# A change to a kernel

A Trainium2 kernel in Tile. Each change is traced through the code before it is run; then its result is given, and at the end why.

## The inputs

From the reference program:

~~~python
D_MODEL = 1024
BATCH = 1
SEQ = 512
DEPTH = 2
GRID_W = 64
CTX_LEN = 256
HEAD_DIM = 64
ROPE_BASE = 10000.0
EPS = 1e-6
NEG_INF = -1e30
Q_BLOCK = 128
MLA_HEADS = 8
MLA_NOPE = 64
MLA_ROPE = 32
MLA_V = 64
MLA_Q_RANK = 256
MLA_KV_RANK = 128
MLA_IN = MLA_Q_RANK + MLA_KV_RANK + MLA_ROPE
NA_HEADS = 8
NA_KR_MAX = 8
NA_KC = 16
NA_CB = 16
NA_KB = 2 * NA_KC
SWA_HEADS = 16
SWA_KV_HEADS = 2
SWA_WINDOW = 128
SWA_BLOCK = 128
D_FF = (-(-8 * D_MODEL // 3) + 255) // 256 * 256
EVEN_IN = MLA_IN + 3 * NA_HEADS * HEAD_DIM
EVEN_OUT = MLA_HEADS * MLA_V + NA_HEADS * HEAD_DIM
ODD_IN = (SWA_HEADS + 2 * SWA_KV_HEADS) * HEAD_DIM
ODD_OUT = SWA_HEADS * HEAD_DIM
N_EVEN = (DEPTH + 1) // 2
N_ODD = DEPTH // 2
kernel_name = 'hybrid_mla_natten_swa_dit'
_drawn_inputs = setup_inputs
def setup_inputs(seed: int = 0) -> dict:
    key = jax.random.key(seed)
    ks = jax.random.split(key, 20)
    nrm = jax.random.normal
    f32 = jnp.float32
    return {
        'x': nrm(ks[0], (BATCH, SEQ, D_MODEL), f32),
        'c': nrm(ks[1], (BATCH, D_MODEL), f32),
        'ctx': nrm(ks[2], (BATCH, CTX_LEN, D_MODEL), f32),
        'c_ctx': nrm(ks[3], (D_MODEL,), f32),
        'mod_w': nrm(ks[4], (DEPTH, D_MODEL, 6 * D_MODEL), f32) * (0.5 * D_MODEL ** -0.5),
        'mod_b': nrm(ks[5], (DEPTH, 6 * D_MODEL), f32) * 0.02,
        'even_w_in': nrm(ks[6], (N_EVEN, D_MODEL, EVEN_IN), f32) * D_MODEL ** -0.5,
        'mla_q_norm': 1.0 + 0.02 * nrm(ks[7], (N_EVEN, MLA_Q_RANK), f32),
        'mla_kv_norm': 1.0 + 0.02 * nrm(ks[8], (N_EVEN, MLA_KV_RANK), f32),
        'mla_w_q_up': nrm(ks[9], (N_EVEN, MLA_Q_RANK, MLA_HEADS * (MLA_NOPE + MLA_ROPE)), f32) * MLA_Q_RANK ** -0.5,
        'mla_w_uk': nrm(ks[10], (N_EVEN, MLA_HEADS, MLA_KV_RANK, MLA_NOPE), f32) * MLA_NOPE ** -0.5,
        'mla_w_uv': nrm(ks[11], (N_EVEN, MLA_HEADS, MLA_KV_RANK, MLA_V), f32) * MLA_KV_RANK ** -0.5,
        'na_rel_bias': 0.2 * nrm(ks[12], (N_EVEN, NA_HEADS, 2 * NA_KR_MAX - 1, 2 * NA_KC - 1), f32),
        'even_w_out': nrm(ks[13], (N_EVEN, EVEN_OUT, D_MODEL), f32) * EVEN_OUT ** -0.5,
        'odd_w_in': nrm(ks[14], (N_ODD, D_MODEL, ODD_IN), f32) * D_MODEL ** -0.5,
        'swa_sinks': nrm(ks[15], (N_ODD, SWA_HEADS), f32),
        'odd_w_out': nrm(ks[16], (N_ODD, ODD_OUT, D_MODEL), f32) * ODD_OUT ** -0.5,
        'ffn_w_gate_up': nrm(ks[17], (DEPTH, D_MODEL, 2 * D_FF), f32) * D_MODEL ** -0.5,
        'ffn_w_down': nrm(ks[18], (DEPTH, D_FF, D_MODEL), f32) * D_FF ** -0.5,
        'final_norm': 1.0 + 0.02 * nrm(ks[19], (D_MODEL,), f32),
    }
def setup_inputs(seed=0):
    import zlib
    import numpy as np
    out = dict(_drawn_inputs(seed))
    spreads = {}
    factors = {'mla_q_norm': 8.0,
     'mla_kv_norm': 8.0,
     'na_rel_bias': 8.0,
     'swa_sinks': 28.791,
     'final_norm': 8.108}
    for name, (base, spread) in spreads.items():
        noise = np.random.default_rng([zlib.crc32(name.encode()), seed]).standard_normal(out[name].shape)
        drawn = base * np.exp(spread * noise) if base else spread * noise
        out[name] = jnp.asarray(drawn.astype(out[name].dtype))
    for name, factor in factors.items():
        out[name] = (out[name] * factor).astype(out[name].dtype)
    return out
~~~

## The kernel

This version passes the check below. Parts that the changes do not touch are left out, as marked.

~~~python
from collections import deque
from contextlib import ExitStack, contextmanager
import numpy as np
import concourse.bass as bass
from concourse import mybir
from concourse._compat import with_exitstack
F32 = mybir.dt.float32
F32R = mybir.dt.float32r
AF = mybir.ActivationFunctionType
ALU = mybir.AluOpType
AX = mybir.AxisListType
P = 128
D = 1024
KT = D // P
NL = 512
NX = 256
NT = NL + NX
GW = 64
CB = 16
NBLK = 4
EPS = 1e-6
BIG = -1e30
NFF = 22
CHUNKS = ((0, 6), (6, 6), (12, 5), (17, 5))
MLA_SCALE = 96.0 ** -0.5
LOWEST = -3.0e38
LATS = slice(0, NL)
CTXS = slice(NL, NT)
BUFS = dict(b=27, part=4, st=12, wr=3, wh=3, wl=3, p=5, ph=4, pl=4, sm=12, nb=3)
PBUFS = dict(s=3, t=2, o=1, d=2)
LAG = 1
L3 = 50
SCHED = dict(schedule_with_timeline_sim=True)
TURN = ("t", "ttd", "ttd")
LOWER = 50
HB = 0
HF = 0
BG = ((0.5, 1, 0.5, 0.5, 0), 4, (4, 0), (0, 0))
STEPS = ((3, 5, 4, 5), 2, 2)
HALVES = (slice(0, 256), slice(256, 512))
SWAP8 = [(i // 16) * 16 + (i % 16 + 8) % 16 for i in range(32)]
SWAP16 = [(i + 16) % 32 for i in range(32)]
def span(n):
    return max(0, n - 1), min(NBLK, n + 2)
@with_exitstack
def hybrid_kernel(ctx: ExitStack, tc, I, out):
    nc = tc.nc
    sb = ctx.enter_context(tc.tile_pool(name="sb", bufs=1))
    ps = ctx.enter_context(tc.tile_pool(name="ps", bufs=1, space=bass.MemoryType.PSUM))
    dr = ctx.enter_context(tc.tile_pool(name="dr", bufs=1, space=bass.MemoryType.DRAM))
    count = [0]
    def T(tag, shape, dt=F32):
        count[0] += 1
        return sb.tile(shape, dt, tag=tag, name=f"{tag}_{count[0]}", bufs=BUFS.get(tag, 1))
    def B(dt=F32, tag="b"):
        return T(tag, [P, NT], dt)
    def PS(tag):
        count[0] += 1
        return ps.tile([P, 512], F32, tag=tag, name=f"ps{tag}_{count[0]}", bufs=PBUFS[tag])
    ring = [0]
    def PG():
        ring[0] += 1
        return PS("stsdtsd"[ring[0] % 7])
    def dma(o, i):
        return nc.sync.dma_start(f(o), f(i))
    V, S, G, PE = nc.vector, nc.scalar, nc.gpsimd, nc.tensor
    def f(ap):
        return ap.bitcast(F32) if ap.dtype == F32R else ap
    def const(name, shape, dt=F32):
        t = T(name if dt is F32 else "nb", shape, F32)
        dma(t, I[name])
        if dt is F32:
            return t
        r = T(name + "_r", shape, dt)
        S.copy(r, t)
        return r
# ... lines 77 to 79 left out
    X = [B() for _ in range(KT)]
# ... lines 81 to 84 left out
    ident = f(ident_r)
# ... lines 86 to 89 left out
    zeros = T("zeros", [P, 1])
# ... lines 91 to 93 left out
    MOD = {}
    dense = [True]
    def mod_tile(l, comp, m, vecs):
        at, ts, one = l * 48 + comp * 8 + m, {}, float(comp in (1, 4))
        for v in vecs:
# ... lines 99 to 131 left out
    def all_mods():
        for comp in (2, 4, 3, 5):
            for m in range(KT):
                yield from mod_tile(0, comp, m, (0, 1))
        for comp in (1, 0):
            for m in range(KT):
                yield from mod_tile(1, comp, m, (0, 1))
        for comp in (2, 4, 3, 5):
            for m in range(KT):
                yield from mod_tile(1, comp, m, (0,))
    mods = all_mods()
    def bg(n=1):
        for _ in range(n):
            next(mods, None)
    def mod(*which):
        while which not in MOD:
            bg()
        return MOD[which]
    def load_w(src, kt, m, eng=None):
        r = T("wr", [P, kt * m])
        dma(r, src)
        h = T("wh", [P, kt, m], F32R)
        hf = h.rearrange("p k m -> p (k m)")
        S.copy(hf, r)
        lo = T("wl", [P, kt, m], F32R)
        (eng or V).tensor_tensor(lo.rearrange("p k m -> p (k m)"), r, f(hf), op=ALU.subtract)
        return h, lo
    def mm3(outs, w, mov, first=True, last=True):
        wh, wl = w
        n = len(mov)
        for o, c in outs:
            for k, (mh, ml) in enumerate(mov):
                PE.matmul(o, wh[:, k], mh[:, c], start=first and k == 0, stop=False)
                PE.matmul(o, wh[:, k], ml[:, c], start=False, stop=False)
                PE.matmul(o, wl[:, k], mh[:, c], start=False, stop=last and k == n - 1)
    def banks(cols, get, rows=P):
        return [(get()[:rows, : c.stop - c.start], c) for c in cols]
    def PQ():
        return PS("d")
    outs = [0, None]
    def PO():
        if PBUFS["o"] > 1:
            return PS("o")[:, :NX]
        outs[0] += 1
        return outs[1][:, HALVES[outs[0] % 2]]
    def split(src, eng=None, dst=None):
        p, n = src.shape
        h, lo = dst or (B(F32R), B(F32R))
        S.copy(h[:p, :n], src)
        (eng or V).tensor_tensor(lo[:p, :n], src, f(h[:p, :n]), op=ALU.subtract)
        return h, lo
    def square_sum(acc, src, c, tag="p"):
        n = c.stop - c.start
        t = B(tag=tag)
        S.activation(t[:, :n], src[:, c], AF.Square)
        if acc is None:
            return t
        V.tensor_tensor(acc[:, :n], acc[:, :n], t[:, :n], op=ALU.add)
        return acc
# ... lines 191 to 206 left out
    def rms(srcs, c, r, get=PQ, tag="p"):
        acc = None
        for s in srcs:
            acc = square_sum(acc, s, c, tag)
        rstd(acc, P * len(srcs), c, r, get, tag)
    def modulate(dst, src, k, r, l, comp, v, c):
        t = B(tag="p")
        h, lo = dst
        sc, sh = mod(l, comp + 1, v, k), mod(l, comp, v, k)
        V.scalar_tensor_tensor(t[:, c], src[:, c], sc, r[:, c], op0=ALU.mult, op1=ALU.mult)
        S.activation(h[:, c], t[:, c], AF.Identity, bias=sh, scale=1.0)
        V.scalar_tensor_tensor(lo[:, c], t[:, c], sh, f(h[:, c]), op0=ALU.add, op1=ALU.subtract)
    class Norm:
        def __init__(self, src, use):
            self.src, self.use, self.acc, self.r = src, use, None, None
        def add(self, k, c):
            self.acc = square_sum(self.acc if k else None, self.src[k], c)
        def rest(self, acc, c, v):
            self.r = self.r or B()
            rstd(acc, D, c, self.r, PG)
            yield
            for k in range(KT):
                self.use(k, self.r, c, v)
                yield
    def modulated(src, l, comp):
        res = []
        def use(k, r, c, v):
            if k == len(res):
                res.append((B(F32R), B(F32R)))
            modulate(res[k], src[k], k, r, l, comp, v, c)
        return Norm(src, use), res
    def rope(dst, src, tabs, swap, scale=1.0, tag="b"):
        p = src.shape[0]
        x, y = B(tag=tag), B(tag=tag)
        S.activation(x[:p, LATS], src, AF.Copy, scale=scale)
        V.stream_shuffle(y[:p, LATS], x[:p, LATS], mask=swap)
        G.tensor_tensor(x[:p, LATS], x[:p, LATS], tabs[:p, 0, :], op=ALU.mult)
        G.tensor_tensor(y[:p, LATS], y[:p, LATS], tabs[:p, 1, :], op=ALU.mult)
        G.tensor_tensor(dst, x[:p, LATS], y[:p, LATS], op=ALU.add)
    def put_v(v, kt, src):
        n = src.shape[1]
        d = v[:, kt * P : (kt + n) * P].rearrange("p (t x) -> p t x", x=P)
        S.copy(d[:, :, :64], src)
        V.tensor_tensor(d[:, :, 64:], src, f(d[:, :, :64]), op=ALU.subtract)
    def finish_pair(po, dn, nq):
        rc, hl = T("sm", [P, 6, 2]), T("sm", [P, 6, 4], F32R)
        h, lo = (hl.rearrange("p q (s x) -> p q s x", x=2)[:, :nq, :, x] for x in range(2))
        V.reciprocal(rc[:, :nq], dn[:, :nq])
        V.tensor_copy(h, rc[:, :nq])
        V.tensor_tensor(lo, rc[:, :nq], f(h), op=ALU.subtract)
        rows = B(F32R, "p")
        for q0, n in ((0, 4), (4, 2))[: 1 if nq == 4 else 2]:
            c = slice(q0 * P, (q0 + n) * P)
            d = PS("t")
            for i in range(n):
                PE.matmul(d[:4, i * P : (i + 1) * P], hl[:, q0 + i, :], ident_r, start=True, stop=True)
            S.copy(rows[:4, c], d[:4, : n * P])
            d = PS("t")
            PE.matmul(d[:, : n * P], sel, rows[:4, c], start=True, stop=True)
            V.tensor_tensor(po[:, c], po[:, c], d[:, : n * P], op=ALU.mult)
    turns, phase = [0], [0]
    def turned(blocks):
        n = len(blocks) * P
        turns[0] += 1
        o = PS(TURN[phase[0]][turns[0] % len(TURN[phase[0]])])
        for i, b in enumerate(blocks):
            PE.transpose(o[:, i * P : (i + 1) * P], b, ident)
        h, lo = T("ph", [P, 512], F32R), T("pl", [P, 512], F32R)
        S.copy(h[:, :n], o[:, :n])
        V.tensor_tensor(lo[:, :n], o[:, :n], f(h[:, :n]), op=ALU.subtract)
        return h, lo
    def weighted(o, v, ps_qk, qtiles):
        kts = sorted({kt for _, kt in ps_qk}, key=lambda kt: (kt < 4, kt))
        qtiles = list(qtiles)
        units, cur = [], []
        for kt in kts:
            qs = [q for q in qtiles if (q, kt) in ps_qk]
            if len(cur) + len(qs) > 4:
                units.append(cur)
                cur = []
            cur += [(kt, q) for q in qs]
        units.append(cur)
        for u in units:
            h, lo = turned([ps_qk[q, kt] for kt, q in u])
            i = 0
            while i < len(u):
                kt = u[i][0]
                n = sum(1 for x in u if x[0] == kt)
                c = slice((u[i][1] - qtiles[0]) * P, (u[i][1] - qtiles[0] + n) * P)
                w = v[:, kt * P : (kt + 1) * P]
                PE.matmul(o[:, c], w, h[:, i * P : (i + n) * P], start=kt == kts[0], stop=False)
                PE.matmul(o[:, c], w, lo[:, i * P : (i + n) * P], start=False, stop=kt == kts[-1])
                i += n
    def gather_out(side, o, dst):
        n = dst.shape[1]
        t = T("pl", [P, 512])
        a, b = 64 * side, 64 - 64 * side
        S.copy(t[a : a + 64, :n], o[b : b + 64, :n])
        V.tensor_tensor(dst[a : a + 64], o[a : a + 64, :n], t[a : a + 64, :n], op=ALU.add)
    def exps(p, c, nm, dn):
        S.activation(p[:, c], p[:, c], AF.Exp, bias=nm, scale=-1.0, accum_out=dn)
    def take(p, c, s, bias, start, nm):
        V.tensor_tensor_reduce(out=p[:, c], in0=s, in1=bias, op0=ALU.add, op1=ALU.min, scale=-1.0, scalar=start,
                               accum_out=nm)
    def latent_job(qs, side, scores, v, reach, bias, start, dn, mx, dst):
        sc = PS("s")
        for i, n in enumerate(qs):
            scores(sc[:, i * NX : (i + 1) * NX], n, CTXS)
        blocks = {}
        for i, n in enumerate(qs):
            a, z = reach(n)
            w = (z - a) * P
            s = PS("s")[:, :w]
            scores(s, n, slice(a * P, z * P))
            p = B(tag="p")
            take(p, slice(w, w + NX), sc[:, i * NX : (i + 1) * NX], zeros.to_broadcast([P, NX]), start, mx(n))
            take(p, slice(0, w), s, bias(n), mx(n), mx(n))
            exps(p, slice(0, w + NX), mx(n), dn(n))
            for j, kt in enumerate([*range(a, z), 4, 5]):
                blocks[n, kt] = p[:, j * P : (j + 1) * P]
        yield
        o = PO()
        weighted(o, v, blocks, qs)
        gather_out(side, o, dst)
    def context_job(side, scores, v, dn, mx, dst):
        sc = PS("s")
        p = B(tag="p")
        blocks = {}
        for i in range(2):
            c = slice(i * NX, (i + 1) * NX)
            scores(sc[:, c], 4 + i, CTXS)
            take(p, c, sc[:, c], zeros.to_broadcast([P, NX]), -LOWEST, mx(4 + i))
            exps(p, c, mx(4 + i), dn(4 + i))
            for j in range(2):
                blocks[i, 4 + j] = p[:, i * NX + j * P : i * NX + (j + 1) * P]
        yield
        o = PO()
        weighted(o, v, blocks, [0, 1])
        gather_out(side, o, dst)
    def head(side, scores, v, reach, bias, start, sums, mins, po, ctx_q, then=None):
        def dn(q):
            return sums[:, q, side : side + 1]
        def mx(q):
            return mins[:, q, side : side + 1]
        def last(job):
            yield from job
            if then:
                beside(then)
        if ctx_q:
            yield context_job(side, scores, v, dn, mx, po[:, CTXS])
        for half in range(2):
            qs = (2 * half, 2 * half + 1)
            job = latent_job(qs, side, scores, v, reach, bias, start, dn, mx, po[:, HALVES[half]])
            yield last(job) if half else job
    @contextmanager
    def shifted(by):
        tc.cur_priority += by
        yield
        tc.cur_priority -= by
    side_work, lower = deque(), [LOWER]
    def step(n=1):
        for _ in range(n):
            while side_work:
                try:
                    with shifted(lower[0]):
                        next(side_work[0])
                    break
                except StopIteration:
                    side_work.popleft()
    def drain(gen=None):
        while side_work and (gen is None or gen in side_work):
            step()
    rate, len_jobs = [(0, 0)], [1]
    def attend(jobs, lag=LAG):
        todo_j = deque()
        outs[1] = PS("o") if PBUFS["o"] == 1 else None
        for j in jobs:
            with shifted(HF):
                next(j)
            todo_j.append(j)
            n, units = rate[0]
            bg(int(len_jobs[0] * units) - int((len_jobs[0] - 1) * units))
            len_jobs[0] += 1
            step(n - n // 2)
            if len(todo_j) > lag:
                with shifted(HB):
                    next(todo_j.popleft(), None)
            step(n // 2)
        for j in todo_j:
            next(j, None)
    def new_q():
        return [T("st", [P, NT], F32R) for _ in range(2)]
    def new_k():
        return [(T("st", [P, NT], F32R), T("st", [P, NT], F32R)) for _ in range(2)]
    def put_q(ts, scale):
        def use(src, c):
            for side, t in enumerate(ts):
                r, x = slice(64 * side, 64 * side + 64), slice(64 - 64 * side, 128 - 64 * side)
                if scale is None:
                    S.copy(t[r, c], src[r])
                    G.tensor_tensor(t[x, c], src[r], f(t[r, c]), op=ALU.subtract)
                    continue
                S.activation(t[r, c], src[r], AF.Copy, scale=scale)
                V.scalar_tensor_tensor(t[x, c], src[r], scale, f(t[r, c]), op0=ALU.mult, op1=ALU.subtract)
        return use
    def put_k(ks):
        def use(src, c):
            for side, (k1, k2) in enumerate(ks):
                r, x = slice(64 * side, 64 * side + 64), slice(64 - 64 * side, 128 - 64 * side)
                S.copy(k1[r, c], src[r])
                S.copy(k1[x, c], src[r])
                V.tensor_tensor(k2[r, c], src[r], f(k1[r, c]), op=ALU.subtract)
                V.tensor_tensor(k2[x, c], src[r], f(k1[r, c]), op=ALU.subtract)
        return use
    def put(t, rows=P, scale=1.0):
        def use(src, c):
            S.activation(t[:rows, c], src, AF.Copy, scale=scale)
        return use
    def stacked_scores(t1, ks):
        def scores(o, q, keys):
            x = t1[:, q * P : (q + 1) * P]
            PE.matmul(o, x, ks[0][:, keys], start=True, stop=False)
            PE.matmul(o, x, ks[1][:, keys], start=False, stop=True)
        return scores
    r = B()
    rms(X, LATS, r, lambda: PS("t"))
    A = [(B(F32R), B(F32R)) for _ in range(KT)]
    def load_start(k):
        w = T("wr", [P, 768])
        dma(w, I["w_start"][k])
        return split(w, dst=(T("wh", [P, 768], F32R), T("wl", [P, 768], F32R)))
    def three(o, a, b, first, last):
        PE.matmul(o, a[0], b[0], start=first, stop=False)
        PE.matmul(o, a[0], b[1], start=False, stop=False)
        PE.matmul(o, a[1], b[0], start=False, stop=last)
    def start_products(k, c, ov, oqk):
        w = load_start(k)
        wv = [x[:, :512] for x in w]
        for i, o in enumerate(ov):
            tok = slice(c.start + i * P, c.start + (i + 1) * P)
            three(o, [x[:, tok] for x in A[k]], wv, k == 0, k == KT - 1)
        for i, o in enumerate(oqk):
            three(o, [x[:, 512 + i * P : 640 + i * P] for x in w], [x[:, c] for x in A[k]], k == 0, k == KT - 1)
    def project(src, use, cols=(LATS, CTXS), m=P, every=2):
        w = load_w(src, KT, m)
        for c in cols:
            o, _ = banks([c], PQ, m)[0]
            for k in range(KT):
                mm3([(o, c)], (w[0][:, k : k + 1], w[1][:, k : k + 1]), A[k : k + 1], k == 0, k == KT - 1)
                if k % every == every - 1:
                    yield
            use(o, c)
    def put_vs(vs, kt, o):
        for h in range(8):
            put_v(vs[h // 2][h % 2], kt, o[:, 64 * h : 64 * h + 64].unsqueeze(1))
    ov = [PS("s"), PS("s"), PS("s"), PS("t")]
    oqk = [PS("d"), PS("d")]
    for k in range(KT):
        for comp in (1, 0):
            for _ in mod_tile(0, comp, k, (0, 1)):
                pass
        modulate(A[k], X[k], k, r, 0, 0, 0, LATS)
        start_products(k, LATS, ov, oqk)
    sel = const("sel", [4, P], F32R)
    VN = [[B(F32R) for _ in range(2)] for _ in range(4)]
    sets = [(new_q(), new_k()) for _ in range(2)]
    put_q(sets[0][0], 0.125)(oqk[0], LATS)
    put_k(sets[0][1])(oqk[1], LATS)
    for t in range(4):
        put_vs(VN, t, ov[t])
    first = [project(I["w_in0"][1], put_q(sets[1][0], 0.125)), project(I["w_in0"][5], put_k(sets[1][1]))]
    for g in first:
        for _ in range(4):
            next(g)
# ... lines 481 to 491 left out
    for t in range(2):
        put_vs(VN, 4 + t, ov[t])
    def beside(gen):
        side_work.append(gen)
        return gen
    def nb_tiles(h):
        ts = [T("nb", [P, 640]) for _ in range(2)]
        for i in range(2):
            dma(ts[i], I["nb"][h, i])
        cut = (slice(0, 256), slice(256, 640), slice(0, 384), slice(384, 640))
        return lambda n: ts[n // 2][:, cut[n]]
    def put_rope(t, tabs, swap, rows=P, scale=1.0, tag="b"):
        def use(src, c):
            if c is LATS:
                rope(t[:rows, c], src, tabs, swap, scale, tag)
            else:
                S.activation(t[:rows, c], src, AF.Copy, scale=scale)
        return use
# ... lines 510 to 513 left out
        for i, (tiles, _) in enumerate(groups):
# ... lines 515 to 540 left out
    rope0 = const("rope0", [P, 2, NL])
    gains = const("mla_gain", [P, 3])
    ON, lat_raw, kr = [], [], []
    def na_operands(p):
        sets.append((new_q(), new_k()))
        yield from project(I["w_in0"][p], put_q(sets[p][0], 0.125))
        yield from project(I["w_in0"][p + 4], put_k(sets[p][1]))
    def latent_raw(i):
        lat_raw.append(B())
        yield from project(I["w_in0"][8 + i], put(lat_raw[i]))
    def finish(po, sums, nq):
        finish_pair(po, sums, nq)
        yield
    def cut(w, a, m):
        return w[0][:, :, a : a + m], w[1][:, :, a : a + m]
    def up(w, mov, use):
        for c in (LATS, CTXS):
            o = banks([c], PQ)
            mm3(o, w, mov)
            use(*o[0])
            yield
    VM, KR, QR, KA, QA, ready = [], [], [], [], ([], []), []
    kn, qn, wu = [], [], {}
    ROPE, NOPE, USED = (slice(64, 96), slice(32, 64)), (slice(0, 64), slice(64, 128)), (slice(0, 96), slice(0, 128))
    def latent_key():
        kr.append(B())
        yield from project(I["w_kr"], put_rope(kr[0], rope0, SWAP8, 32, tag="p"), m=32)
    def latent_norms():
        groups = [(lat_raw[2:], 2), (lat_raw[:2], 0)]
        yield from gained(groups)
        wu["ckv"], wu["cq"] = groups
    def mla_prepare():
        wu["kv"] = load_w(I["w_ukv"], 2, 512, G)
        w = load_w(I["w_qr"], 2, 256, G)
        wu["qn"] = load_w(I["w_qn"], 2, 512, G)
        KR.extend(split(kr[0][:32, :NT], V))
        VM.extend([B(F32R) for _ in range(2)] for _ in range(4))
        yield
        yield from pair_ups(0)
        for i in range(2):
            t = B()
            yield from up(cut(w, i * P, P), wu["cq"], put_rope(t, rope0, SWAP8, scale=MLA_SCALE))
            QR.append(split(t, V))
            if i == 0:
                ready.append(latent_operands(0))
    def pair_ups(p):
        kn.append(B())
        qn.append(B())
        wk = wu["kv"]
        yield from up(cut((wk[0][:, 0:1], wk[1][:, 0:1]), p * P, P), wu["ckv"], put(kn[p]))
        yield from up(cut(wu["qn"], p * P, P), wu["cq"], put(qn[p], scale=MLA_SCALE))
        for t0, n in ((0, 4), (4, 2)):
            o = PQ()
            for i in range(n):
                tok = slice((t0 + i) * P, (t0 + i + 1) * P)
                three(o[:, i * P : (i + 1) * P], [x[:, tok] for x in wu["ckv"][0]],
                      [x[:, 1, p * P : (p + 1) * P] for x in wk], True, True)
            for s in range(2):
                put_v(VM[p][s], t0, o[:, : n * P].rearrange("p (t x) -> p t x", x=P)[:, :, 64 * s : 64 * s + 64])
            yield
    def latent_operands(h):
        p, s = divmod(h, 2)
        r, u = NOPE[s], USED[s]
        rr = slice(32 * (h % 4), 32 * (h % 4) + 32)
        if p < 2:
            if p == 0:
                KA.append([T("st", [P, NT], F32R) for _ in range(2)])
            QA[s].append([T("st", [P, NT], F32R) for _ in range(2)])
            for t in [*(KA[s] if p == 0 else ()), *QA[s][p]] if s else ():
                V.tensor_copy(t[:32], zeros[:32].to_broadcast([32, NT]))
            if p == 0:
                for i in range(2):
                    V.tensor_copy(KA[s][i][ROPE[s]], KR[i][:32])
        (ka, kc), (qa, qb) = KA[s], QA[s][p % 2]
        for x, (hi, lo) in ((kn[p], (ka, kc)), (qn[p], (qa, qb))):
            S.copy(hi[r], x[r])
            G.tensor_tensor(lo[r], x[r], f(hi[r]), op=ALU.subtract)
        G.dma_start(qa[ROPE[s]], QR[h // 4][0][rr])
        G.dma_start(qb[ROPE[s]], QR[h // 4][1][rr])
        def scores(o, q, keys):
            q = slice(q * P, (q + 1) * P)
            PE.matmul(o, qa[u, q], ka[u, keys], start=True, stop=False)
            PE.matmul(o, qb[u, q], ka[u, keys], start=False, stop=False)
            PE.matmul(o, qa[u, q], kc[u, keys], start=False, stop=True)
        return scores
    def na_jobs():
        for p in range(4):
            gs = [beside(g) for g in first] if p == 0 else [beside(na_operands(p + 1))] if p < 3 else []
            gs += [beside(latent_raw(i)) for i in ((), (0, 1), (2,), ())[p]]
            if p == 2:
                gs += [beside(latent_key())]
            if p == 3:
                lower[0] = L3
                beside(latent_norms())
                beside(mla_prepare())
            rate[0] = STEPS[0][p], BG[0][p]
            po = B()
            sums, mins = T("sm", [P, 6, 2]), T("sm", [P, 6, 2])
            for s in range(2):
                t1, ks = sets[p]
                yield from head(s, stacked_scores(t1[s], ks[s]), VN[p][s], span, nb_tiles(2 * p + s), -LOWEST, sums, mins,
                                po, True, finish(po, sums, 6) if s else None)
            for g in gs:
                drain(g)
            ON.append(po)
    dense[0] = False
    attend(na_jobs())
    drain()
    OM, O, ONE, OME = [], [], V, (V, V, V, V)
    def mla_jobs():
        phase[0], lower[0] = 1, LOWER
        rate[0] = STEPS[1], BG[0][4]
        ready.append(latent_operands(1))
        for h in range(8):
            p, s = divmod(h, 2)
            if s == 0:
                g = beside(pair_ups(p + 1)) if p < 3 else None
                po = B()
                sums, mins = T("sm", [P, 6, 2]), T("sm", [P, 6, 2])
            yield from head(s, ready[h], VM[p][s], lambda n: (0, 4), lambda n: zeros.to_broadcast([P, NL]), -LOWEST, sums,
                            mins, po, True, finish(po, sums, 6) if s else None)
            if s == 0 and g:
                drain(g)
            if h < 6:
                ready.append(latent_operands(h + 2))
            if h == 6:
                O.extend(split(o, ONE) for o in ON)
            if s == 1:
                OM.append(po)
    attend(mla_jobs())
    drain()
    dense[0] = True
    H = []
# ... lines 674 to 677 left out
    O += [split(o, OME[i], (B(F32R, "st"), B(F32R, "st"))) for i, o in enumerate(OM)]
    def add_residual(m, o, l, comp, v, c, dst=None):
        g = mod(l, comp, v, m)
        if dst is None or v:
            V.scalar_tensor_tensor((dst or H[m])[:, c], o, g, H[m][:, c], op0=ALU.mult, op1=ALU.add)
            return
        d = dst[:, c].rearrange("p (r n c) -> p n r c", n=4, r=8)
        for n in range(NBLK):
            b = slice(n * P, (n + 1) * P)
            V.scalar_tensor_tensor(d[:, n], o[:, b].rearrange("p (r c) -> p r c", r=8), g,
                                   H[m][:, b].rearrange("p (r c) -> p r c", r=8), op0=ALU.mult, op1=ALU.add)
    def output(src, mov, l, comp, streams, norm, units, dst=None):
        rest = iter(())
        for i, (c, v) in enumerate(streams):
            for m in range(KT):
                w = load_w(src(m), len(mov), P)
                o = banks([c], PG)
                mm3(o, w, mov)
                add_residual(m, o[0][0], l, comp, v, c, dst and dst[m])
                norm.add(m, c)
                next(rest, None)
                bg(units[i])
            for _ in rest:
                pass
            rest = norm.rest(norm.acc, c, v)
        for _ in rest:
# ... lines 704 to 742 left out
    H = new
    parked = []
    for k in range(KT):
        t = dr.tile([P, NL], F32, name=f"parked{k}")
        dma(t, H[k][:, LATS])
        parked.append(t)
    rope1 = T("rope0", [P, 2, NL])
# ... lines 750 to 752 left out
    sink_bc = const("sink_bc", [P, 16])
    sink_neg = T("sink_neg", [P, 16])
    V.tensor_scalar(sink_neg, sink_bc, -1.0, None, op0=ALU.mult)
    k32, v32, KS = B(), B(), new_k()
    beside(project(I["w_in1"][8], put_rope(k32, rope1, SWAP16)))
    drain()
    put_k(KS)(k32, slice(0, NT))
    beside(project(I["w_in1"][9], put(v32)))
    drain()
    VS = [B(F32R), B(F32R)]
    for t in range(6):
        o = PS("t")
        PE.transpose(o[:, :P], v32[:, t * P : (t + 1) * P], ident)
        for s in range(2):
            put_v(VS[s], t, o[:, :P].rearrange("p (t x) -> p t x", x=P)[:, :, 64 * s : 64 * s + 64])
    def swa_bias(n):
        a, z = span(n)
        return mask[:, (a - n + 1) * P : (z - n + 1) * P]
    sets = {}
    def swa_queries(p):
        q, sets[p] = B(), new_q()
        yield from project(I["w_in1"][p], put_rope(q, rope1, SWAP16, scale=0.125), (LATS,))
        put_q(sets[p], None)(q[:, LATS], LATS)
    OS, O = [], []
    def swa_finish(p, po, sums, mins):
        extra = T("sm", [P, 4, 2])
        for s in range(2):
            S.activation(extra[:, :, s], mins[:, :4, s], AF.Exp, bias=sink_bc[:, 2 * p + s : 2 * p + s + 1], scale=1.0)
        V.tensor_tensor(sums[:, :4], sums[:, :4], extra, op=ALU.add)
        finish_pair(po, sums, 4)
        yield
    def swa_jobs():
        for p in range(8):
            kv = p // 4
            g = beside(swa_queries(p + 2)) if p < 6 else None
            po = B()
            sums, mins = T("sm", [P, 6, 2]), T("sm", [P, 6, 2])
            for s in range(2):
                h = 2 * p + s
                yield from head(s, stacked_scores(sets[p][s], KS[kv]), VS[kv], span, swa_bias, sink_neg[:, h : h + 1], sums,
                                mins, po, False, swa_finish(p, po, sums, mins) if s else None)
            if g:
                drain(g)
            OS.append(po)
    beside(swa_queries(0))
    beside(swa_queries(1))
    drain()
    phase[0] = 2
    rate[0] = STEPS[2], 0
    attend(swa_jobs())
    drain()
    H = []
# ... lines 805 to 808 left out
    O = [split(o[:, LATS], dst=(B(F32R, "st"), B(F32R))) for o in OS]
    norm, a = modulated(H, 1, 3)
    output(lambda m: I["w_out1"][m], O, 1, 2, STREAMS1, norm, (0, 0))
    def finished(m, r, c, v):
        o = B(tag="p")
        V.scalar_tensor_tensor(o[:, c], H[m][:, c], fn[:, m : m + 1], r[:, c], op0=ALU.mult, op1=ALU.mult)
        dma(out[m, :, c], o[:, c])
    fn = const("final_norm", [P, 8])
    ffn(1, a, STREAMS1, None, Norm(H, finished))
def _panels(w, m=P):
    k, n = w.shape
    return np.ascontiguousarray(w.reshape(k // P, P, n // m, m).transpose(2, 1, 0, 3)).reshape(n // m, P, -1)
def _rope_table(pos, half, rep):
    inv = (np.float32(10000.0) ** (-np.arange(0, half, 2, dtype=np.float32) / np.float32(half))).astype(np.float32)
    rows = []
    for x in pos:
        ang = inv[:, None] * x.astype(np.float32)[None, :]
        c, s = np.cos(ang), np.sin(ang)
        rows.append(np.stack([np.concatenate([c, c]), np.concatenate([-s, s])], axis=1))
    return np.ascontiguousarray(np.tile(np.concatenate(rows), (rep, 1, 1)).astype(np.float32))
def _arrange(a):
# ... lines 830 to 852 left out
    bias = np.pad(a["na_rel_bias"][0], ((0, 0), (0, 0), (0, 1)), constant_values=BIG)
# ... lines 854 to 862 left out
    r["nb"] = np.concatenate(tiles, axis=2).reshape(8, P, 2, 640).transpose(0, 2, 1, 3)
# ... lines 864 to 866 left out
    dn = a["ffn_w_down"].reshape(2, NFF, P, KT, P)
# ... lines 868 to 871 left out
    r["sink_bc"] = np.tile(s[None], (P, 1))
# ... lines 873 to 879 left out
_INS = ['x', 'c', 'ctx', 'c_ctx', 'mod_w', 'mod_b', 'even_w_in', 'mla_q_norm', 'mla_kv_norm', 'mla_w_q_up',
        'mla_w_uk', 'mla_w_uv', 'na_rel_bias', 'even_w_out', 'odd_w_in', 'swa_sinks', 'odd_w_out',
        'ffn_w_gate_up', 'ffn_w_down', 'final_norm']
_OUTS = [((1, 512, 1024), 'float32')]
def kernel(**inputs):
# ... lines 885 to 891 left out
    for name, a in _arrange({n: _np.asarray(inputs[n]) for n in _INS}).items():
        arrays[f"in_{name}_dram"] = a
        args[name] = nc.dram_tensor(f"in_{name}_dram", a.shape, _mybir.dt.from_np(a.dtype), kind="ExternalInput").ap()
    out = nc.dram_tensor("out_0_dram", (KT, P, NL), F32, kind="ExternalOutput").ap()
# ... lines 896 to 901 left out
~~~

## The check

Each version is built for the chip and then run in the instruction-level simulator with its race detector on. The run must end, and the outputs must be finite and agree with the reference within bounds. A version can fail by a data race, a semaphore race, a deadlock, NaN or inf, wrong values, a read of memory that it has not written, or a refusal by the build. The simulator fills memory that was never written with NaN and refuses most reads of bytes that still belong to an earlier tile. Tile gives a tile its slot at its first write; tiles of one tag take their slots in the order in which the code first writes them, while other ready work may be reordered; a deadlock over slots is found when the kernel is built.

## Change 1, to the kernel above

~~~diff
--- before.py
+++ after.py
@@ -26,17 +26,19 @@
 LOWEST = -3.0e38
 LATS = slice(0, NL)
 CTXS = slice(NL, NT)
-BUFS = dict(b=27, part=4, st=12, wr=3, wh=3, wl=3, p=5, ph=4, pl=4, sm=12, nb=3)
+BUFS = dict(b=25, part=4, st=12, wr=3, wh=3, wl=3, p=8, ph=4, pl=4, sm=10, nb=2)
 PBUFS = dict(s=3, t=2, o=1, d=2)
 LAG = 1
 L3 = 50
 SCHED = dict(schedule_with_timeline_sim=True)
-TURN = ("t", "ttd", "ttd")
+TURN = ("ttd","ttd","ttd")
 LOWER = 50
 HB = 0
 HF = 0
-BG = ((0.5, 1, 0.5, 0.5, 0), 4, (4, 0), (0, 0))
-STEPS = ((3, 5, 4, 5), 2, 2)
+LOE = {(0, 2, 0): None, (0, 2, 1): 1, (0, 5, 0): None, (0, 5, 1): None, (1, 2, 0): None, (1, 2, 1): None, (1, 5, 0): None, (1, 5, 1): None}
+PATTERN = ("fbsfbsfbsfs",) * 3
+BG = ((1, 2, 1, 1, 0), 4, (2, 0), (0, 0))
+STEPS = ((6, 10, 8, 10), 3, 4)
 HALVES = (slice(0, 256), slice(256, 512))
 SWAP8 = [(i // 16) * 16 + (i % 16 + 8) % 16 for i in range(32)]
 SWAP16 = [(i + 16) % 32 for i in range(32)]
@@ -154,7 +156,7 @@
         hf = h.rearrange("p k m -> p (k m)")
         S.copy(hf, r)
         lo = T("wl", [P, kt, m], F32R)
-        (eng or V).tensor_tensor(lo.rearrange("p k m -> p (k m)"), r, f(hf), op=ALU.subtract)
+        (G if eng else V).tensor_tensor(lo.rearrange("p k m -> p (k m)"), r, f(hf), op=ALU.subtract)
         return h, lo
     def mm3(outs, w, mov, first=True, last=True):
         wh, wl = w
@@ -254,15 +256,15 @@
         V.reciprocal(rc[:, :nq], dn[:, :nq])
         V.tensor_copy(h, rc[:, :nq])
         V.tensor_tensor(lo, rc[:, :nq], f(h), op=ALU.subtract)
-        rows = B(F32R, "p")
         for q0, n in ((0, 4), (4, 2))[: 1 if nq == 4 else 2]:
             c = slice(q0 * P, (q0 + n) * P)
             d = PS("t")
             for i in range(n):
                 PE.matmul(d[:4, i * P : (i + 1) * P], hl[:, q0 + i, :], ident_r, start=True, stop=True)
-            S.copy(rows[:4, c], d[:4, : n * P])
+            rows = T("pl", [P, 512], F32R)
+            S.copy(rows[:4, : n * P], d[:4, : n * P])
             d = PS("t")
-            PE.matmul(d[:, : n * P], sel, rows[:4, c], start=True, stop=True)
+            PE.matmul(d[:, : n * P], sel, rows[:4, : n * P], start=True, stop=True)
             V.tensor_tensor(po[:, c], po[:, c], d[:, : n * P], op=ALU.mult)
     turns, phase = [0], [0]
     def turned(blocks):
@@ -275,89 +277,95 @@
         S.copy(h[:, :n], o[:, :n])
         V.tensor_tensor(lo[:, :n], o[:, :n], f(h[:, :n]), op=ALU.subtract)
         return h, lo
-    def weighted(o, v, ps_qk, qtiles):
-        kts = sorted({kt for _, kt in ps_qk}, key=lambda kt: (kt < 4, kt))
-        qtiles = list(qtiles)
+    def units_of(blocks, qtiles):
         units, cur = [], []
-        for kt in kts:
-            qs = [q for q in qtiles if (q, kt) in ps_qk]
+        for kt in sorted({kt for _, kt in blocks}, key=lambda kt: (kt < 4, kt)):
+            qs = [q for q in qtiles if (q, kt) in blocks]
             if len(cur) + len(qs) > 4:
                 units.append(cur)
                 cur = []
             cur += [(kt, q) for q in qs]
-        units.append(cur)
-        for u in units:
-            h, lo = turned([ps_qk[q, kt] for kt, q in u])
-            i = 0
-            while i < len(u):
-                kt = u[i][0]
-                n = sum(1 for x in u if x[0] == kt)
-                c = slice((u[i][1] - qtiles[0]) * P, (u[i][1] - qtiles[0] + n) * P)
-                w = v[:, kt * P : (kt + 1) * P]
-                PE.matmul(o[:, c], w, h[:, i * P : (i + n) * P], start=kt == kts[0], stop=False)
-                PE.matmul(o[:, c], w, lo[:, i * P : (i + n) * P], start=False, stop=kt == kts[-1])
-                i += n
-    def gather_out(side, o, dst):
-        n = dst.shape[1]
-        t = T("pl", [P, 512])
-        a, b = 64 * side, 64 - 64 * side
-        S.copy(t[a : a + 64, :n], o[b : b + 64, :n])
-        V.tensor_tensor(dst[a : a + 64], o[a : a + 64, :n], t[a : a + 64, :n], op=ALU.add)
+        return units + [cur]
+    def weighted(o, lanes):
+        us = [units_of(blocks, qs) for _, blocks, qs in lanes]
+        for n in range(len(us[0])):
+            parts = [turned([blocks[q, kt] for kt, q in us[i][n]]) for i, (_, blocks, _) in enumerate(lanes)]
+            at = 0
+            while at < len(us[0][n]):
+                runs = []
+                for i, (v, _, qs) in enumerate(lanes):
+                    kt, q = us[i][n][at]
+                    w = sum(1 for x in us[i][n] if x[0] == kt)
+                    r = slice(64 * i, 64 * i + 64)
+                    c = slice((q - qs[0]) * P, (q - qs[0] + w) * P)
+                    first, last = (n, at) == (0, 0), n == len(us[i]) - 1 and at + w == len(us[i][n])
+                    vh, vl = (v[:, kt * P + x : kt * P + x + 64] for x in (0, 64))
+                    ph, pl = (x[:, at * P : (at + w) * P] for x in parts[i])
+                    runs.append((o[r, c], ((vh, ph, first, False), (vh, pl, False, False), (vl, ph, False, last))))
+                for k in range(3):
+                    for d, ops in runs:
+                        x, y, first, last = ops[k]
+                        PE.matmul(d, x, y, start=first, stop=last)
+                at += w
+            yield
     def exps(p, c, nm, dn):
         S.activation(p[:, c], p[:, c], AF.Exp, bias=nm, scale=-1.0, accum_out=dn)
     def take(p, c, s, bias, start, nm):
         V.tensor_tensor_reduce(out=p[:, c], in0=s, in1=bias, op0=ALU.add, op1=ALU.min, scale=-1.0, scalar=start,
                                accum_out=nm)
-    def latent_job(qs, side, scores, v, reach, bias, start, dn, mx, dst):
+    class Head:
+        def __init__(self, side, scores, v, reach, bias, start, sums, mins):
+            self.side, self.scores, self.v, self.reach, self.bias, self.start = side, scores, v, reach, bias, start
+            self.dn = lambda q: sums[:, q, side : side + 1]
+            self.mx = lambda q: mins[:, q, side : side + 1]
+    def latent_lane(h, qs, blocks):
         sc = PS("s")
         for i, n in enumerate(qs):
-            scores(sc[:, i * NX : (i + 1) * NX], n, CTXS)
-        blocks = {}
+            h.scores(sc[:, i * NX : (i + 1) * NX], n, CTXS)
         for i, n in enumerate(qs):
-            a, z = reach(n)
+            a, z = h.reach(n)
             w = (z - a) * P
             s = PS("s")[:, :w]
-            scores(s, n, slice(a * P, z * P))
+            h.scores(s, n, slice(a * P, z * P))
             p = B(tag="p")
-            take(p, slice(w, w + NX), sc[:, i * NX : (i + 1) * NX], zeros.to_broadcast([P, NX]), start, mx(n))
-            take(p, slice(0, w), s, bias(n), mx(n), mx(n))
-            exps(p, slice(0, w + NX), mx(n), dn(n))
+            take(p, slice(w, w + NX), sc[:, i * NX : (i + 1) * NX], zeros.to_broadcast([P, NX]), h.start, h.mx(n))
+            take(p, slice(0, w), s, h.bias(n), h.mx(n), h.mx(n))
+            exps(p, slice(0, w + NX), h.mx(n), h.dn(n))
             for j, kt in enumerate([*range(a, z), 4, 5]):
                 blocks[n, kt] = p[:, j * P : (j + 1) * P]
-        yield
+            yield True
+    def context_lane(h, qs, blocks):
+        sc, p = PS("s"), B(tag="p")
+        for i, n in enumerate(qs):
+            c = slice(i * NX, (i + 1) * NX)
+            h.scores(sc[:, c], n, CTXS)
+            take(p, c, sc[:, c], zeros.to_broadcast([P, NX]), -LOWEST, h.mx(n))
+            exps(p, c, h.mx(n), h.dn(n))
+            for j in range(2):
+                blocks[n, 4 + j] = p[:, i * NX + j * P : i * NX + (j + 1) * P]
+        yield True
+    def job(lanes, use, then=None):
+        all_blocks = [{} for _ in lanes]
+        for (h, qs), blocks in zip(lanes, all_blocks):
+            yield from (latent_lane if qs[0] < 4 else context_lane)(h, qs, blocks)
+        yield False
         o = PO()
-        weighted(o, v, blocks, qs)
-        gather_out(side, o, dst)
-    def context_job(side, scores, v, dn, mx, dst):
-        sc = PS("s")
-        p = B(tag="p")
-        blocks = {}
-        for i in range(2):
-            c = slice(i * NX, (i + 1) * NX)
-            scores(sc[:, c], 4 + i, CTXS)
-            take(p, c, sc[:, c], zeros.to_broadcast([P, NX]), -LOWEST, mx(4 + i))
-            exps(p, c, mx(4 + i), dn(4 + i))
-            for j in range(2):
-                blocks[i, 4 + j] = p[:, i * NX + j * P : i * NX + (j + 1) * P]
-        yield
-        o = PO()
-        weighted(o, v, blocks, [0, 1])
-        gather_out(side, o, dst)
-    def head(side, scores, v, reach, bias, start, sums, mins, po, ctx_q, then=None):
-        def dn(q):
-            return sums[:, q, side : side + 1]
-        def mx(q):
-            return mins[:, q, side : side + 1]
-        def last(job):
-            yield from job
-            if then:
-                beside(then)
-        if ctx_q:
-            yield context_job(side, scores, v, dn, mx, po[:, CTXS])
-        for half in range(2):
-            qs = (2 * half, 2 * half + 1)
-            job = latent_job(qs, side, scores, v, reach, bias, start, dn, mx, po[:, HALVES[half]])
-            yield last(job) if half else job
+        yield from weighted(o, [(h.v, blocks, qs) for (h, qs), blocks in zip(lanes, all_blocks)])
+        use(o)
+        if then:
+            beside(then)
+    def pair_jobs(hs, po, ctx_q, then):
+        for qs in (((4, 5),) if ctx_q else ()) + ((0, 1), (2, 3)):
+            c = slice(qs[0] * P, qs[0] * P + NX)
+            yield job([(h, qs) for h in hs], lambda o, c=c: S.copy(po[:, c], o), then if qs[0] == 2 else None)
+    def head_jobs(h, po, then):
+        r = slice(64 * h.side, 64 * h.side + 64)
+        for qs in ((4,), (5,)), ((0, 1), (2, 3)):
+            def use(o, qs=qs):
+                for i, x in enumerate(qs):
+                    c = slice(x[0] * P, (x[-1] + 1) * P)
+                    S.copy(po[r, c], o[64 * i : 64 * i + 64, : c.stop - c.start])
+            yield job([(h, x) for x in qs], use, then if qs[0][0] == 0 else None)
     @contextmanager
     def shifted(by):
         tc.cur_priority += by
@@ -378,22 +386,32 @@
             step()
     rate, len_jobs = [(0, 0)], [1]
     def attend(jobs, lag=LAG):
-        todo_j = deque()
+        todo = deque()
         outs[1] = PS("o") if PBUFS["o"] == 1 else None
         for j in jobs:
-            with shifted(HF):
-                next(j)
-            todo_j.append(j)
             n, units = rate[0]
             bg(int(len_jobs[0] * units) - int((len_jobs[0] - 1) * units))
             len_jobs[0] += 1
-            step(n - n // 2)
-            if len(todo_j) > lag:
-                with shifted(HB):
-                    next(todo_j.popleft(), None)
-            step(n // 2)
-        for j in todo_j:
-            next(j, None)
+            pattern = PATTERN[phase[0]]
+            sides, back, front = pattern.count("s"), todo.popleft() if len(todo) >= lag else None, True
+            i = 0
+            for x in pattern:
+                if x == "s":
+                    step((i + 1) * n // sides - i * n // sides)
+                    i += 1
+                elif x == "f":
+                    front = front and next(j)
+                elif back:
+                    back = None if next(back, back) is back else back
+            while front:
+                front = next(j)
+            if back:
+                for _ in back:
+                    pass
+            todo.append(j)
+        for j in todo:
+            for _ in j:
+                pass
     def new_q():
         return [T("st", [P, NT], F32R) for _ in range(2)]
     def new_k():
@@ -636,10 +654,11 @@
             rate[0] = STEPS[0][p], BG[0][p]
             po = B()
             sums, mins = T("sm", [P, 6, 2]), T("sm", [P, 6, 2])
+            hs = []
             for s in range(2):
                 t1, ks = sets[p]
-                yield from head(s, stacked_scores(t1[s], ks[s]), VN[p][s], span, nb_tiles(2 * p + s), -LOWEST, sums, mins,
-                                po, True, finish(po, sums, 6) if s else None)
+                hs.append(Head(s, stacked_scores(t1[s], ks[s]), VN[p][s], span, nb_tiles(2 * p + s), -LOWEST, sums, mins))
+            yield from pair_jobs(hs, po, True, finish(po, sums, 6))
             for g in gs:
                 drain(g)
             ON.append(po)
@@ -657,8 +676,8 @@
                 g = beside(pair_ups(p + 1)) if p < 3 else None
                 po = B()
                 sums, mins = T("sm", [P, 6, 2]), T("sm", [P, 6, 2])
-            yield from head(s, ready[h], VM[p][s], lambda n: (0, 4), lambda n: zeros.to_broadcast([P, NL]), -LOWEST, sums,
-                            mins, po, True, finish(po, sums, 6) if s else None)
+            yield from head_jobs(Head(s, ready[h], VM[p][s], lambda n: (0, 4), lambda n: zeros.to_broadcast([P, NL]),
+                                      -LOWEST, sums, mins), po, finish(po, sums, 6) if s else None)
             if s == 0 and g:
                 drain(g)
             if h < 6:
@@ -690,7 +709,7 @@
         rest = iter(())
         for i, (c, v) in enumerate(streams):
             for m in range(KT):
-                w = load_w(src(m), len(mov), P)
+                w = load_w(src(m), len(mov), P, LOE[l, comp, i])
                 o = banks([c], PG)
                 mm3(o, w, mov)
                 add_residual(m, o[0][0], l, comp, v, c, dst and dst[m])
@@ -787,10 +806,9 @@
             g = beside(swa_queries(p + 2)) if p < 6 else None
             po = B()
             sums, mins = T("sm", [P, 6, 2]), T("sm", [P, 6, 2])
-            for s in range(2):
-                h = 2 * p + s
-                yield from head(s, stacked_scores(sets[p][s], KS[kv]), VS[kv], span, swa_bias, sink_neg[:, h : h + 1], sums,
-                                mins, po, False, swa_finish(p, po, sums, mins) if s else None)
+            hs = [Head(s, stacked_scores(sets[p][s], KS[kv]), VS[kv], span, swa_bias,
+                       sink_neg[:, 2 * p + s : 2 * p + s + 1], sums, mins) for s in range(2)]
+            yield from pair_jobs(hs, po, False, swa_finish(p, po, sums, mins))
             if g:
                 drain(g)
             OS.append(po)
~~~

### Trace

1. The hunks, in order.
 - Constants: `b` 27→25, `p` 5→8, `sm` 12→10, `nb` 3→2. Constants: `TURN[0]` goes from `"t"` to `"ttd"`, so `turned` in phase 0 now also uses PSUM tag `d` (2 slots). `LOE` and `PATTERN` are new, and the rates in `BG` and `STEPS` change.
 - `load_w`: the low half is computed on GpSimd when `eng` is truthy.
 - `finish_pair`: `rows` moves from tag `p` to tag `pl`, `[P, 512]`, per group.
 - `weighted`: a generator over two lanes. Outputs are `o[0:64]` and `o[64:128]`, stationary operands are 64 columns wide, and there are three products per run.
 - `gather_out` goes; `S.copy` into `po` replaces it. `Head`, `latent_lane`, `context_lane`, `job`, `pair_jobs` and `head_jobs` are new.
 - `attend`: fronts, backs and side steps are interleaved by pattern.
 - `na_jobs`, `mla_jobs`, `swa_jobs`: callers. `output` indexes `LOE[l, comp, i]`.

2. Does the new accumulation hold? For `qs=(0,1)` the spans are (0,2) and (0,3). The units are [4,4,5,5], [0,0,1,1], [2]. The first run is kt 4, w=2, columns 0..256, with `first` true, so it covers all of a lane's output. Later runs add. For `qs=(2,3)`, the units are [4,4,5,5], [1,2,2], [3,3], with runs of widths 2, 2, 1, 2 and 2. Both lanes have equal structure.
 The Trainium skill's PSUM page says a starting matmul clears bits over its bank and the quadrants it writes. Lane 0 writes quadrants 0-1 and lane 1 writes 2-3, so neither clears the other. The other half of the bank holds a finished sum, whose data survives. This closes.

3. Are the values the same? `put_v` stores the high part in columns 0..63 of each 128 block and the low part in 64..127. The slices `kt * P + x` for x = 0 and 64 match that. Products vh·ph, vh·pl and vl·ph are kept; vl·pl is dropped, a second-order term. `S.copy` places lane i at partitions 64i, or at `r` for one head, so the values agree. The outputs start at partition 0 or 64, legal column tile positions per the tensor engine page.

4. `nb=2`: both heads' tiles are now requested before the pair's jobs, in the order h0t0, h0t1, h1t0, h1t1. Job (0,1) lane 0 reads h0t0, after which h1t0 can take that slot for lane 1. Job (2,3) reads h0t1, then h1t1, whose slot can come from h1t0. The order is servable.

5. `p=8`: a latent job takes 2 lanes × 2 tiles = 4, and at lag 1 two jobs are open, so 8. `rows` no longer takes one. By itself this fits. SBUF growth is +9216 −6144 −2560 −192 bytes, about 320; the total cannot be formed from the printed lines.

6. Do 25 `b` slots suffice in `na_jobs`? The tiles of tag `b` with later readers:
 - `A`: 16 tiles, read by every `project`, up to `na_operands(3)`, `latent_raw(2)` and `latent_key` at p=2.
 - `VN`: 8 tiles, a pair being released after that pair's last `weighted`.
 - `po`: one per pair, kept in `ON` until `O.extend(split(o, ONE) for o in ON)`.
 - `lat_raw` and `kr`: kept for the MLA part.
 At p=0: 16+8+1 = 25, which fits.
 At p=1: A 16, VN[1..3] 6, ON[0] 1, the new `po` 1, `lat_raw[0]` 1 make 25. `lat_raw[1]` is the 26th.
 At p=2, before VN[2] is released: 16+4+2+1+3+1 = 27, the old constant exactly. So the old count is explained, and 25 is short by one at p=1 and two at p=2.

7. A shortage may only delay. Which release can give `lat_raw[1]` its slot? `A` still has the p=2 projections to serve, and those come later. `ON[0]`, `po` and `lat_raw[0]` live past the loop. VN[2] and VN[3] serve later pairs. Only VN[1] remains, and its last readers are the back half of pair 1's third job (`vh, vl` of both lanes).

8. Code order around that job. At p=1 the side queue holds `na_operands(2)` (16 yields), `latent_raw(0)` (8), `latent_raw(1)` (8), then `finish`. `STEPS[0][1]` is 10, and three jobs give 30 steps. Steps 25 onward belong to `latent_raw(1)`, and its LATS `use` is met at step 29, in the third iteration. That iteration's back is pair 1's second job. On resuming after the third yield, `for g in gs: drain(g)` writes out the rest of `latent_raw(1)`, including the CTXS product. Only then does p=2's first job reach `todo.popleft()` for pair 1's third job. So both `latent_raw(1)` products precede that back in code.

9. Is that back independent of the waiting evacuation? `project` takes each product from `PQ()`, that is `PS("d")`. The LATS tile keeps its `d` slot until `S.activation(t[:rows, c], src, ...)` writes `lat_raw[1]`, which is waiting for a `b` slot. The CTXS product takes the other `d` slot and is read by an activation into the same `lat_raw[1]`, which has no slot. `PBUFS` gives `d` two slots, so both are held.
 The third job's back calls `turned` for 3 units × 2 lanes = 6 tiles. With `"ttd"`, any three consecutive calls include one `d`, so two of the six want `d`. Those tiles follow the two `latent_raw(1)` tiles in first-write order for the tag and cannot overtake them. Hence:
 - the `d` tile of `turned` waits for `lat_raw[1]` to be written;
 - `lat_raw[1]` waits for VN[1] to be released;
 - VN[1] waits for `weighted`, which needs that `turned`.
 This is a cycle. The old `TURN[0] = "t"` kept `turned` off `d` here, and 27 slots removed the first wait.

10. Could priority reordering break it? Slots within `b` and within `d` follow code order, so running other work early changes neither queue. Lines 481 to 491 and `mod_tile` are left out; any `b` tile they kept would only raise the count.

11. Remaining places: `LOE` has keys for comps 2 and 5 of both layers; the `ffn` call into `output` is not shown. `rows` in `pl` is written by `S.copy` on partitions 0..3 before the matmul reads the same columns. `swa_jobs` keeps no `A` set in the shown lines.

12. Weighing: the arithmetic, the PSUM sharing and the `nb` order hold. The slot cycle at pair 1 follows from order and counts on every schedule, and p=2 is tighter still. The forecast is a deadlock over slots, found when the kernel is built; what could overturn it is an unseen reduction of the live `A` set in the omitted lines.

Verdict before the run: it deadlocks (chance of passing: 8 in 100).

### Result

The version deadlocked.

~~~text
DeadlockException: Deadlock detected!
Tile rope0_2181_11031 (needed by I-11032, InstDMACopy from kernel.py::67) is waiting for a slot of tag 'rope0' of pool 'sb' (bufs=1); all of that tag's slots are held by rope0_261_1083.
Tile b_421_1877 (needed by I-1946, InstActivation from kernel.py::441) is waiting for a slot of tag 'b' of pool 'sb' (bufs=25); all of that tag's slots are held by b_187_661, b_188_662, b_189_663, b_190_664, b_191_665, b_192_666, b_264_1088, b_29_133, b_30_134, b_31_135, b_328_1394, b_32_136, b_33_137, b_34_138, b_35_139, b_36_140, b_37_141, b_38_142, b_393_1724, b_39_143, b_40_144, b_41_145, b_42_146, b_43_147, b_44_148.
Tile psd_456_2021 (needed by I-2022, InstMatmult from kernel.py::275) is waiting for a slot of tag 'd' of pool 'ps' (bufs=2); all of that tag's slots are held by psd_425_1884, psd_437_1947.
Tile wh_547_2508 (needed by I-2509, InstTensorCopy from kernel.py::157) is waiting for a slot of tag 'wh' of pool 'sb' (bufs=3); all of that tag's slots are held by wh_469_2059, wh_499_2229, wh_522_2374.
Tile wr_605_2743 (needed by I-2744, InstDMACopy from kernel.py::67) is waiting for a slot of tag 'wr' of pool 'sb' (bufs=3); all of that tag's slots are held by wr_487_2176, wr_546_2506, wr_568_2604.
Tile pst_480_2126 (needed by I-2127, InstMatmult from kernel.py::275) is waiting for a slot of tag 't' of pool 'ps' (bufs=2); all of that tag's slots are held by pst_459_2030, pst_474_2086.
Tile p_506_2274 (needed by I-2275, InstCustomDveAnt from kernel.py::314) is waiting for a slot of tag 'p' of pool 'sb' (bufs=8); all of that tag's slots are held by p_405_1779, p_414_1830, p_428_1899, p_436_1936, p_455_2012, p_473_2077, p_491_2189, p_503_2249.
Tile pss_511_2321 (needed by I-2322, InstMatmult from kernel.py::446) is waiting for a slot of tag 's' of pool 'ps' (bufs=3); all of that tag's slots are held by pss_504_2266, pss_505_2271, pss_508_2299.
[cut]
~~~

## Trying a fix

Step 9 found this cycle: `b_421` is `lat_raw[1]`, refused by all 25 `b` slots; `psd_425` and `psd_437` are its two undrained products; `psd_456` is the tile of `turned` behind them. `TURN[0]` must leave tag `d` again; restoring `b=27` would cost 6144 bytes.

~~~diff
--- before.py
+++ after.py
@@ -32,5 +32,5 @@
 L3 = 50
 SCHED = dict(schedule_with_timeline_sim=True)
-TURN = ("ttd","ttd","ttd")
+TURN = ("t", "ttd", "ttd")
 LOWER = 50
 HB = 0
~~~

In phase 0 the backs then take only tag `t`, so pair 1's last back can finish and release `VN[1]` for `lat_raw[1]` and the next `po`. At pair 2, `lat_raw[2]` and `kr` likewise wait for `VN[2]`. Space is unchanged. The SWA part appears to peak at 25 `b` tiles, at pair 4. The main risk is a slot wait in the left-out modulation or norm lines; success is likelier than not. Chance of passing: 77 in 100.

The patched version was refused by the build.

~~~text
DOES NOT COMPILE: (Matmult: I-1214)Source Kernel "kernel:"File "kernel.py",line 308 [INTERNAL_ERROR] [NCC_IXCG864] ISA check failed
 6# 0x000056282540859B in bin/walrus_driver
[cut]
~~~

### A second try, on top of the first

The run shows the slot cycle gone: the build now reaches code generation, where a fault that the deadlock hid shows. The message, cut after its stack, refuses Matmult I-1214 at line 308. Counting from lines 275 and 314 of the first message, that is `PE.matmul(d, x, y, start=first, stop=last)` in `weighted`. Lane 1 writes `o[r, c]` with `r` 64 to 128, from `F32R` operands 64 columns wide. The Trainium skill's PSUM page says float32r matmuls force the full column group, which likely cannot start at column 64; step 3 weighed the start partition without the dtype. The old 128-column products started at partition 0, as the other printed products do. A repair can supply operands free to use a column tile: `F32` views, through `f`, of the same bytes, keeping both lanes and all three products.

~~~diff
--- before.py
+++ after.py
@@ -306,5 +306,5 @@
                     for d, ops in runs:
                         x, y, first, last = ops[k]
-                        PE.matmul(d, x, y, start=first, stop=last)
+                        PE.matmul(d, f(x), f(y), start=first, stop=last)
                 at += w
             yield
~~~

The `F32` views read the same stored high and low parts, so the three products keep at least their old precision, and no tile, slot or byte is added. Both lanes change, so one dtype serves the whole bank. Quadrants 0-1 and 2-3 still keep separate written bits. The risk is that the ISA check refuses a 64-column tile for `F32` as well, or refuses another line after this one. Chance of passing: 68 in 100.

The patched version passed the check.

The run confirms that the slot cycle is gone and that `F32` views pass the ISA check; the patched version was not run on a chip. Both faults are cured. It gives up `TURN[0]`'s use of tag `d` and the `F32R` form of the `weighted` products; lane 0's view was not tested alone. "`TURN[0]` must leave tag `d`" is too strong: more `b` slots would also break that cycle, space permitting. The peak of 25 and the column rule's limit at 64 were guesses, the first at left-out lines.

## Why change 1 failed

Two rules decide the deadlock: a tag has as many slots as its constant says, and, as the check states, tiles of one tag are first written in code order. A shortage of `b` is a deadlock, and not just a delay, when the only work that can free a slot needs a tag whose slots all stay held until that `b` slot is granted. Before the change, `b=27` left no shortage at pairs 1 and 2 by the count of step 6, and `"t"` kept `turned` off `d` in this phase; the patched version restores only the latter.

The second fault concerns operands: a float32r matmul takes the full column group, so an output that starts at partition 64 likely cannot be encoded. The 32-column `F32R` product of `latent_key` starts at partition 0 and passes, so a narrow output alone is not refused.

On a chip. The build stops while the instructions are being ordered, so no program exists and nothing reaches a chip.

The trace in hindsight. The forecast of a deadlock was right, by the real cause; steps 6 to 9 decided it.

Step 3 missed the second fault: "legal column tile positions" does not hold for the `F32R` operands: the first try's run was refused at that line, and with only the views changed to `F32` the second passed. That lane 1 is the one refused is inferred.

The printed lines do not bear out step 7 where it counts `lat_raw[0]` among those that "live past the loop": `latent_norms` is queued at `p == 3`, inside the loop, and `gained` is left out. The point stands, because that is still later than needed.

Step 9 slips in "27 slots removed the first wait": they remove the second wait of its list, that of `lat_raw[1]` for `VN[1]`.

Step 11 is false in "`swa_jobs` keeps no `A` set": `swa_queries` calls `project`, which reads `A[k : k + 1]` for every k.

The shortage at p=2 remains in the patched version, with 25 slots for the 27 tiles of step 6, but it only delays, since VN[2] can be released without tag `d`. Step 12 left the omitted lines open; the 25 holders in the message bear out the count of step 6 at p=1.

To carry over. When a change cuts a tag's `bufs` or moves tiles to another PSUM tag, list the live tiles of each tag at every loop turn in code order. Then check whether the work that frees the missing slot needs a tag whose slots stay held until that slot is granted. When it moves a matmul's output off partition 0, check the operands' dtype as well as the start partition.
